# A change to a kernel

A Trainium2 kernel in raw Bass. Each change is traced through the code before it is run; then its result is given, and at the end why.

## The inputs

From the reference program:

~~~python
D_MODEL = 2048
BATCH = 1
SEQ = 256
DEPTH = 1
ATTN_WIDTH = D_MODEL // 2
ATTN_HEAD_DIM = 128
N_ATTN_HEADS = ATTN_WIDTH // ATTN_HEAD_DIM
SSM_WIDTH = D_MODEL - ATTN_WIDTH
SSM_HEAD_DIM = 64
N_SSM_HEADS = SSM_WIDTH // SSM_HEAD_DIM
N_SSM_GROUPS = 2
SSM_HEADS_PER_GROUP = N_SSM_HEADS // N_SSM_GROUPS
D_STATE = 128
SSM_CONV = 4
SSM_CHUNK = 256
SSM_CONV_CH = SSM_WIDTH + 2 * N_SSM_GROUPS * D_STATE
MOBA_BLOCK = 256
MOBA_TOPK = 3
MOBA_Q_CHUNK = 32
REL_BUCKETS = 32
REL_MAX_DIST = 128
FFN_DIM = 5632
FFN_CONV = 3
IN_COLS = 3 * ATTN_WIDTH + 2 * SSM_WIDTH + 2 * N_SSM_GROUPS * D_STATE + N_SSM_HEADS
EPS = 1e-6
D_MIX = D_MODEL
D_RWKV = D_MIX // 2
RWKV_HEAD = 64
RWKV_HEADS = D_RWKV // RWKV_HEAD
D_POOL = D_MIX - D_RWKV
POOL_WINDOWS = (2, 4, 8, 16)
N_POOL_GROUPS = len(POOL_WINDOWS)
POOL_GROUP = D_POOL // N_POOL_GROUPS
DECAY_LORA = max(32, int(round(1.8 * D_RWKV ** 0.5 / 32)) * 32)
AAA_LORA = max(32, int(round(1.8 * D_RWKV ** 0.5 / 32)) * 32)
def setup_inputs(seed=0):
    out = dict(first_inputs(seed))
    for name, value in second_inputs(seed + 1).items():
        if name != "x":
            out[name + "_2"] = value
    return out
def setup_inputs(seed=0):
    import zlib
    import numpy as np
    out = dict(_drawn_inputs(seed))
    spreads = {}
    factors = {'b_ada': 3.378,
     'norm_mix_g': 2.854,
     'attn_norm_g': 4.889,
     'conv_ssm_b': 8.0,
     'd_skip': 21.514,
     'ssm_norm_g': 4.38,
     'norm_ffn_g': 3.214,
     'conv_ffn_b': 8.0,
     'b_ada_2': 3.534,
     'w2_2': 2.808,
     'a0_2': 5.474,
     'ln_x_w_2': 5.15,
     'ln_x_b_2': 33.223,
     'pool_b_2': 21.428,
     'conv_b_2': 8.0,
     'pool_scale_2': 3.737,
     'norm2_g_2': 3.203}
    for name, (base, spread) in spreads.items():
        noise = np.random.default_rng([zlib.crc32(name.encode()), seed]).standard_normal(out[name].shape)
        drawn = base * np.exp(spread * noise) if base else spread * noise
        out[name] = jnp.asarray(drawn.astype(out[name].dtype))
    for name, factor in factors.items():
        out[name] = (out[name] * factor).astype(out[name].dtype)
    return out
~~~

## The kernel

This version passes the check below. Parts that the changes do not touch are left out, as marked.

~~~python
from contextlib import ExitStack
import numpy as np
import concourse.bass as bass
from concourse import mybir
F32 = mybir.dt.float32
F32R = mybir.dt.float32r
ALU = mybir.AluOpType
ACT = mybir.ActivationFunctionType
AX_X = mybir.AxisListType.X
P = 128
D = 2048
T = 256
KT = D // P
# ... lines 14 to 26 left out
LN_SHIFT = 20
LN2 = float(np.log(2.0))
ADA_FIRST = 32
# ... lines 30 to 41 stand in the diff
U_DN1B = U_UP1B + 4 * FFN_B
U_LORA = U_DN1B + 2 * FFN_B
U_POOL = U_LORA + LORA_TILES
# ... lines 45 to 47 left out
U_DN2A = U_UP2A + 4 * FFN_A
U_UP2B = U_DN2A + 2 * FFN_A
U_DN2B = U_UP2B + 4 * FFN_B
# ... lines 51 to 57 stand in the diff
MODS = 6 * KT
PARAMS = [("b_ada", 2 * MODS), ("mix_g", KT), ("ffn_g", KT), ("final_g", KT), ("mix_g2", KT), ("ffn_g2", KT),
          ("final_g2", KT), ("attn_g", HT), ("ssm_g", HT), ("ssm_cw", 48), ("ssm_cb", 12), ("d_skip", HT),
# ... lines 61 to 70 left out
CCOL, _n = {}, 0
for _name, _w in CONSTS:
    CCOL[_name] = _n
# ... lines 74 to 107 left out
class Steps:
    def __init__(self, eng, sem):
        self.eng, self.sem, self.off, self.k = eng, sem, 0, 0
    def add(self, ins):
        ins.then_inc(self.sem, 1)
        self.k += 1
    def settle(self):
        self.eng.wait_ge(self.sem, self.off + self.k)
    def link(self, ins):
        self.add(ins)
        self.settle()
def build_program(nc, a, out):
    with ExitStack() as ctx:
        def sem(name):
            return ctx.enter_context(nc.semaphore(name))
        def sb(stack, name, shape, dt=F32):
            return stack.enter_context(nc.sbuf_tensor(name, shape, dt))
        with ExitStack() as under:
            w_lo = sb(under, "w_lo", [P, 4, UNIT], F32R)
        w_raw = sb(ctx, "w_raw", [P, 4, UNIT])
# ... lines 128 to 134 stand in the diff
            pool_raw = sb(under, "pool_raw", [P, HT, T])
        x = sb(ctx, "x", [P, KT, T])
        h_hi = sb(ctx, "h_hi", [P, KT, T], F32R)
        h_lo = sb(ctx, "h_lo", [P, KT, T], F32R)
        par = sb(ctx, "par", [P, NPAR])
        mod = sb(ctx, "mod", [P, 2 * MODS])
        gain = sb(ctx, "gain", [P, KT])
        half_shift = sb(ctx, "half_shift", [P, 1])
        ident = sb(ctx, "ident", [P, P])
        ones = sb(ctx, "ones", [P, P])
        with ExitStack() as under:
            scan_m = sb(under, "scan_m", [P, T])
            lora_wa = sb(under, "lora_wa", [P, 2, P])
# ... lines 148 to 153 stand in the diff
            conv_y = sb(s, "conv_y", [P, 2, 4, T])
            silu_g = sb(s, "silu_g", [P, 2, T])
            prod = sb(s, "prod", [P, 2, T])
        with ExitStack() as s:
# ... lines 158 to 163 left out
            qk = sb(s, "qk", [P, 16, T])
# ... lines 165 to 168 left out
            with ExitStack() as t:
                bias = [sb(t, "bias", [P, 4, T]), bias_b]
# ... lines 171 to 183 left out
        with ExitStack() as s:
# ... lines 185 to 199 left out
            with ExitStack() as t:
# ... lines 201 to 206 left out
                tok = [sb(t, f"tok{i}", [P, 3, 2, P]) for i in range(2)]
# ... lines 208 to 215 left out
        scratch = nc.dram_tensor("bias_rows", [HEADS, 384], F32, kind="Internal")
        w_loaded = [sem(f"w_loaded{i}") for i in range(4)]
        ada_loaded = [sem(f"ada_loaded{i}") for i in range(2)]
        par_in, c_in, c2_in, x_in, relb_in = sem("par_in"), sem("c_in"), sem("c2_in"), sem("x_in"), sem("relb_in")
# ... lines 220 to 226 stand in the diff
        n_t, n_hi, n_lo = sem("n_t"), sem("n_hi"), sem("n_lo")
        x_ready = sem("x_normed")
        hid_tap, hid_silu, hid_prod, hid_hi_s, hid_lo_s = (
            sem("hid_tap"), sem("hid_silu"), sem("hid_prod"), sem("hid_hi_ready"), sem("hid_lo_ready"))
        down_evac = sem("down_evac")
        stored = sem("stored")
        con_in, wkv_con_in, pool_in = sem("con_in"), sem("wkv_con_in"), sem("pool_in")
        bias_built, bias_out, bias_in = sem("bias_built"), sem("bias_out"), [sem(f"bias_in{b}") for b in range(2)]
        lora_wa_in, lora_g_in, x_out = sem("lora_wa_in"), sem("lora_g_in"), sem("x_out")
        x_back = [sem(f"x_back{i}") for i in range(3)]
        def pcol(name, j=0, n=1, rows=P):
            return par[0:rows, PCOL[name] + j:PCOL[name] + j + n]
        def at(t3, j):
            return t3[:, bass.ds(j, 1), :].rearrange("p a t -> p (a t)")
        def col(t2, j):
            return t2[:, bass.ds(j, 1)]
        def pc(name, j):
            return par[:, bass.ds(PCOL[name] + j, 1)]
        made = {}
        def S(name):
            if name not in made:
                made[name] = sem(name)
            return made[name]
# ... lines 250 to 255 stand in the diff
            return ps[:, b, a0:a1]
        def chunk_runs(eng, c0, c1, e0, body):
            n = (c1 - c0) // 2
            if n >= 2:
                with eng.Fori(0, n) as i:
                    body(i * 2 + c0, (e0 + c0) % 2)
                    body(i * 2 + (c0 + 1), (e0 + c0 + 1) % 2)
                c0 += 2 * n
            for c in range(c0, c1):
                body(c, (e0 + c) % 2)
        def down_order(e_next):
            first = 8 * (e_next % 2)
# ... lines 268 to 270 left out
        def _(sp):
            def load_w(u, slot, first=False):
                if not first:
                    sp.wait_ge(units_used, u - 1)
                src = a["w_stream"][bass.ds(u, 1)].rearrange("a p n -> p (a n)")
                sp.dma_start(w_raw[:, slot], src).then_inc(w_loaded[slot], 16)
            def units(u0, u1):
                n = (u1 - u0) // 4
                if n >= 2:
                    with sp.Fori(0, n) as g:
                        for j in range(4):
                            load_w(4 * g + (u0 + j), (u0 + j) % 4)
# ... lines 283 to 309 stand in the diff
            for b in range(2):
                if b:
                    sp.wait_ge(n_lo, N_ATT)
                else:
                    sp.wait_ge(S("ssm_y"), 8)
                src = bass.AP(tensor=scratch, offset=b * 4 * 384, ap=[[1, P], [384, 4], [1, T]])
                sp.dma_start(bias[b][:], src).then_inc(bias_in[b], 16)
# ... lines 317 to 320 left out
            sp.dma_start(recip[:].rearrange("p a t -> p (a t)"), a["consts"][:, CCOL["recip"]:CCOL["recip"] + 1024]).then_inc(pool_in, 16)
            sp.dma_start(wcon[:], a["consts"][:, CCOL["head64"]:CCOL["tri"]]).then_inc(wkv_con_in, 16)
            def load_lora_wa(i):
                src = a["lora_wa"][2 * i:2 * i + 2].rearrange("a p n -> p a n")
                sp.dma_start(lora_wa[:], src).then_inc(lora_wa_in, 16)
            def load_lora_g(i):
                src = a["lora_g"][2 * i:2 * i + 2].rearrange("a p k n -> p a k n")
# ... lines 328 to 358 left out
        def ssm_head(pe, mm, h):
            pe.wait_ge(S("lm"), h + 1)
            j, rows = h // 2, slice(64 * (h % 2), 64 * (h % 2) + 64)
            if h % 2 == 0 and j >= 2:
                pe.wait_ge(S("ssm_y"), j - 1)
            xs = slice(64 * h, 64 * h + 64)
# ... lines 365 to 389 left out
        def wkv_pe(pe, mm, pair, i):
            head64 = wk_const("head64", P)
            both = groups(i)
            units = beside(i)
# ... lines 394 to 514 left out
            for s, g, b in both:
                pe.wait_ge(S("u"), of(i, 4, 3, s))
                for k, src, n in ((0, u_tok[s], 0), (1, tok[s][:, 2], 2)):
                    for t in range(2):
                        for h, p in enumerate(HALVES):
                            for e, rows in enumerate(HALVES):
                                last = mm(ps[rows, b + h, T + t * 64:T + t * 64 + 64], src[p, t, rows],
                                          mats[s][p, 2 * e + t, n, :], start=k == 0 and t == 0, stop=k == 1 and t == 1,
                                          skip_group_check=True)
# ... lines 524 to 544 left out
        def _(pe):
# ... lines 546 to 554 left out
            def three(o, hi, lo, r_hi, r_lo, first, last, **kw):
                mm(o, hi, r_hi, start=first, stop=False, **kw)
                mm(o, hi, r_lo, start=False, stop=False, **kw)
                return mm(o, lo, r_hi, start=False, stop=last, **kw)
            def chunk(u0, e0, n0, kind, n_all=UNITS, i0=0):
                def body(c, par_):
                    pe.wait_ge(act_evac, c + (e0 + 1))
                    pe.wait_ge(dve_evac, c + (e0 + 1))
                    for i in range(i0, 4):
                        pe.wait_ge(lo_ready, 4 * c + (u0 + i + 1))
                        pe.wait_ge(n_lo, min(n0 + (16 if kind == "tile" else 4 * i + 4), n_all))
                        w_h, w_l = w_hi[:, slot_of(i, u0) % 2], w_lo[:, slot_of(i, u0)]
# ... lines 567 to 589 left out
            def down(u0, hc0, e_next, n):
                pe.wait_ge(act_evac, e_next + 2)
                pe.wait_ge(dve_evac, e_next + 2)
                def body(b, first=False):
                    for i in range(4):
                        pe.wait_ge(hid_lo_s, 2 * b + (hc0 + i // 2 + 1))
                        pe.wait_ge(lo_ready, 4 * b + (u0 + i + 1))
                        w_h, w_l = w_hi[:, slot_of(i, u0) % 2], w_lo[:, slot_of(i, u0)]
                        for j in range(16):
                            w = slice(j * P, j * P + P)
                            o = ps[:, j // 2, (j % 2) * T:(j % 2) * T + T]
                            last = three(o, w_h[:, w], w_l[:, w], at(hid_hi, 4 * b + i),
                                         at(hid_lo, 4 * b + i), first and i == 0 and j % 2 == 0, False,
                                         skip_group_check=True)
# ... lines 604 to 610 left out
            def pair(u, n, k0, first, n0=None, ks=(0, 8)):
# ... lines 612 to 614 left out
                w_h, w_l = w_hi[:, u % 2], w_lo[:, u % 4]
# ... lines 616 to 622 left out
                if ks[1] == 8:
                    last.then_inc(units_used, 1)
            def lora_tile(i):
                u = U_LORA + i
                pe.wait_ge(lo_ready, u + 1)
                w_h, w_l = w_hi[:, u % 2], w_lo[:, u % 4]
                o = ps[:, (C_LORA + i // 2) % 2, (i % 2) * T:(i % 2) * T + T]
                for k in range(KT):
                    if i == 0:
                        pe.wait_ge(n_lo, N_H2 + k + 1)
                    w = slice(k * P, k * P + P)
                    last = three(o, w_h[:, w], w_l[:, w], h_hi[:, k], h_lo[:, k], k == 0, k == KT - 1)
# ... lines 635 to 643 stand in the diff
            for j in range(4):
                last = nc.tensor.transpose(ps[:, 0, 16 * j:16 * j + 16], dtcs[:, j // 2, (j % 2) * P:(j % 2) * P + P],
# ... lines 646 to 744 left out
        def wkv_act(act, A, hi_unit, evac, i):
            both = groups(i)
            units = [u[0] for u in beside(i)]
# ... lines 748 to 817 left out
            if i == 2:
                nc.scalar.copy(h_hi[:, 0:4], y_raw[:]).then_inc(n_hi, 4)
            for s, g, b in both:
                act.wait_ge(S("y_var"), g + 1)
                A(wtmp[s][:, 1], wtmp[s][:, 1], ACT.Ln).then_inc(S("y_ln"), 1)
            for s, g, b in both:
                act.wait_ge(S("y_ln"), g + 1)
                A(wtmp[s][:, 1], wtmp[s][:, 1], ACT.Exp, scale=-0.5).then_inc(S("y_rsqrt"), 1)
            if i >= 2:
                for s, g, b in both:
                    act.wait_ge(n_t, N_RWKV + g + 1)
                    nc.scalar.copy(h_hi[:, g], wtmp[s][:, 2]).then_inc(n_hi, 1)
        @block.scalar
        def _(act):
            A = nc.scalar.activation
            act.nop().then_inc(act_evac, 2)
            def hi(c, i, u0):
# ... lines 835 to 845 stand in the diff
                act.wait_ge(units_used, 4 * c + (u0 + 4 + 2))
            def stat(s, tiles, dst_free, down_done=None):
                act.wait_ge(n_lo, dst_free)
                for k, src in enumerate(tiles):
# ... lines 850 to 854 left out
                    A(tmp[:, q % 4], src, ACT.Square).then_inc(sq_ready, 1)
            def root(s):
                act.wait_ge(var_ready, s + 1)
                A(rstd[:, s % 2], rstd[:, s % 2], ACT.Sqrt).then_inc(root_ready, 1)
            def norm(n0, dst, shifts):
                for k in range(len(shifts)):
                    act.wait_ge(n_t, n0 + k + 1)
                    A(h_hi[:, dst + k], tmp[:, (n0 + k) % 4], ACT.Identity, bias=shifts[k]).then_inc(n_hi, 1)
            def stream(u0, e0, c0, c1, evac, u_next):
                hi(c0, 2, u0)
                hi(c0, 3, u0)
                def body(c, par_):
                    hi(c, 0, u0)
                    hi(c, 1, u0)
                    evac[0](c - 1, 1 - par_)
                    hi(c, 2, u0)
                    evac[1](c - 1, 1 - par_)
                    hi(c, 3, u0)
                    evac[2](c - 1, 1 - par_)
                chunk_runs(act, c0 + 1, c1, e0, body)
                hi(0, 0, u_next)
                for f in evac:
                    f(c1 - 1, (e0 + c1 - 1) % 2)
                hi(0, 1, u_next)
            def none(c, par_):
                pass
            xs = [x[:, k] for k in range(KT)]
            zero = [pcol("zero")] * KT
            act.wait_ge(c_in, 16)
# ... lines 884 to 895 stand in the diff
                        j = 4 * (c - 1) + i
# ... lines 897 to 918 stand in the diff
                hi(c, 2, U_IN1)
                in1_silu(c - 1, (c - 1) % 2)
                hi(c, 3, U_IN1)
                if c == 3:
                    act.wait_ge(S("dt_in"), 1)
                    A(sp_w[:, 1], sp_w[:, 1], ACT.Exp).then_inc(S("dt_exp"), 1)
# ... lines 925 to 931 stand in the diff
                A(lm[:, h % 4], lm[:, h % 4], ACT.Exp).then_inc(S("decay"), 1)
            for g in range(2):
                act.wait_ge(S("ssm_gated"), g + 1)
                stat(1 + g, [xbc[:, 4 * g + k] for k in range(4)], N_H1 + 16)
# ... lines 936 to 938 left out
            for b in range(2):
                act.wait_ge(S("logits"), b + 1)
                A(logit[b][:], logit[b][:], ACT.Exp).then_inc(S("exps"), 1)
            for b in range(2):
                act.wait_ge(S("probs_turned"), b + 1)
                nc.scalar.copy(prob_t[b][:], ps[:, 4 * b:4 * b + 4, 0:384]).then_inc(S("prob_t"), 1)
# ... lines 945 to 1234 left out
        def _(dve):
            V = nc.vector
            stt, ts, tt = V.scalar_tensor_tensor, V.tensor_scalar, V.tensor_tensor
            steps = Steps(dve, dve_step)
            dve.nop().then_inc(dve_evac, 2)
            def lo(c, i, u0):
                if absent(c, i, u0):
                    return
                slot = slot_of(i, u0)
                dve.wait_ge(hi_ready, 4 * c + (u0 + i + 1))
                tt(w_lo[:, slot], w_raw[:, slot], w_hi[:, slot % 2].bitcast(F32), ALU.subtract).then_inc(lo_ready, 1)
            def lo_unit(u):
                dve.wait_ge(hi_ready, u + 1)
                tt(w_lo[:, u % 4], w_raw[:, u % 4], w_hi[:, u % 2].bitcast(F32), ALU.subtract).then_inc(lo_ready, 1)
# ... lines 1249 to 1266 stand in the diff
            def inverse(s):
                dve.wait_ge(root_ready, s + 1)
                V.reciprocal(rstd[:, s % 2], rstd[:, s % 2]).then_inc(rstd_ready, 1)
                dve.wait_ge(rstd_ready, s + 1)
            def norm(n0, s, src, gains, shifts, dst):
                for k0 in range(0, len(src), 4):
                    dve.wait_ge(n_lo, n0 + k0)
                    for k in range(k0, k0 + 4):
                        stt(out=tmp[:, (n0 + k) % 4], in0=src[k], scalar=gains[k], in1=rstd[:, s % 2], op0=ALU.mult,
                            op1=ALU.mult).then_inc(n_t, 1)
                    for k in range(k0, k0 + 4):
                        dve.wait_ge(n_hi, n0 + k + 1)
# ... lines 1279 to 1285 stand in the diff
            def finish(c, e0, evac, u_next):
                lo(0, 0, u_next)
# ... lines 1288 to 1290 left out
            def stream(u0, e0, c0, c1, evac, p0, pairs, u_next=None):
                def some_ada(c, i, odd):
                    for q in ada_after(pairs, i):
                        ada(pairs * c + (p0 - pairs * c0 + q), (p0 + q + pairs * (odd - c0)) % 2)
                for i in range(4):
                    if i >= 2:
                        lo(c0, i, u0)
                    some_ada(c0, i, c0 % 2)
                def body(c, par_):
                    lo(c, 0, u0)
                    some_ada(c, 0, (par_ - e0) % 2)
                    lo(c, 1, u0)
                    evac[0](c - 1, 1 - par_)
                    some_ada(c, 1, (par_ - e0) % 2)
                    lo(c, 2, u0)
                    evac[1](c - 1, 1 - par_)
                    some_ada(c, 2, (par_ - e0) % 2)
                    lo(c, 3, u0)
                    evac[2](c - 1, 1 - par_)
                    some_ada(c, 3, (par_ - e0) % 2)
                chunk_runs(dve, c0 + 1, c1, e0, body)
                if u_next is not None:
                    finish(c1 - 1, e0, evac, u_next)
# ... lines 1314 to 1321 left out
                pass
            xs = [x[:, k] for k in range(KT)]
# ... lines 1324 to 1344 stand in the diff
                            last = stt(out=xbc[:, j, d:T], in0=ps[:, 4 * par_ + i, 0:T - d],
                                       scalar=pcol("ssm_cw", 4 * j + 3 - d), in1=xbc[:, j, d:T], op0=ALU.mult,
                                       op1=ALU.add)
                            if d == 3 and i == 3:
                                last.then_inc(dve_evac, 1)
                            else:
# ... lines 1351 to 1363 stand in the diff
                NA = sp_w[:, 4, 0:1]
                dve.wait_ge(S("dt_exp"), 2)
                steps.link(ts(SV, EV, 2.0, None, ALU.add))
                steps.link(V.reciprocal(SV, SV))
# ... lines 1368 to 1370 left out
                for k in range(8, 0, -1):
                    steps.link(stt(out=EV, in0=EV, scalar=1.0 / (2 * k + 1), in1=S2, op0=ALU.add, op1=ALU.mult))
                steps.link(stt(out=EV, in0=EV, scalar=1.0, in1=SV, op0=ALU.add, op1=ALU.mult))
                steps.link(ts(XV, XV, 0.0, None, ALU.max))
                steps.link(stt(out=dtcs[:, 0], in0=EV, scalar=2.0, in1=XV, op0=ALU.mult, op1=ALU.add))
# ... lines 1376 to 1395 stand in the diff
            dve.wait_ge(S("cb"), 1)
            dve.wait_ge(con_in, 48)
# ... lines 1398 to 1433 left out
            head_y(SSM_HEADS - 1)
            dve.wait_ge(S("ssm_y"), 8)
# ... lines 1436 to 1447 stand in the diff
                for i in range(4):
                    h = 4 * b + i
                    stt(out=logit[b][:, i, 0:T], in0=ps[:, h, 0:T], scalar=P ** -0.5, in1=bias[b][:, i, ::-1],
# ... lines 1451 to 1460 left out
            for b in range(2):
                dve.wait_ge(S("exps"), b + 1)
                V.tensor_reduce(att_s[b][:, 0:4], logit[b][:, :, 0:T], AX_X, ALU.add)
                steps.link(V.tensor_reduce(att_s[b][:, 4:8], logit[b][:, :, T:384], AX_X, ALU.add))
                steps.link(V.reciprocal(att_r[b][:], att_s[b][:]))
                for q, (o, n) in enumerate(((0, T), (T, P))):
# ... lines 1467 to 1472 stand in the diff
            def add_to_x(u0, gate0):
                def f(c, par_):
                    chunk_done(c, u0)
                    for i in range(4):
                        last = stt(out=at(x, 4 * c + i), in0=bank(4 * par_ + i), scalar=col(mod, 4 * c + (gate0 + i)),
                                   in1=at(x, 4 * c + i), op0=ALU.mult, op1=ALU.add)
                    last.then_inc(dve_evac, 1)
                return (f, none, none)
            def hidden(e0, hc0, par_name):
                def taps(c, par_):
                    dve.wait_ge(act_evac, c + (e0 + 3))
# ... lines 1484 to 1496 left out
                def rest(c, par_):
                    dve.wait_ge(hid_hi_s, c + (hc0 + 1))
                    tt(hid_lo[:, bass.ds(2 * c, 2)], prod[:], hid_hi[:, bass.ds(2 * c, 2)].bitcast(F32),
                       ALU.subtract).then_inc(hid_lo_s, 1)
                return (taps, product, rest)
            def down(u0, n, gate0, p0, pairs, e_next, done, u_next=None):
# ... lines 1503 to 1512 left out
                else:
                    with dve.Fori(1, n // 4) as b:
# ... lines 1515 to 1522 stand in the diff
                    if k % 4 == 3:
                        last.then_inc(down_evac, 1)
# ... lines 1525 to 1532 stand in the diff
            norm(N_F1, 4, xs, gains_of(SCALE_F, "ffn_g"), [mod[:, SHIFT_F + k:SHIFT_F + k + 1] for k in range(KT)], 0)
            ev = hidden(UP1A, 0, "fcw")
            stream(U_UP1A, UP1A, 0, 8, ev, 80, 2)
# ... lines 1536 to 1565 left out
            dve.nop().then_inc(S("mu1"), 1)
            steps.add(ts(ka1[:], pcol("k_a", 0, HT), -1.0, 1.0, ALU.mult, ALU.add))
            steps.add(V.memset(half_shift[:], 0.5 * LN_SHIFT * LN2))
            var(6, D)
# ... lines 1570 to 1576 stand in the diff
                for i in tiles:
                    dst, n = ((wa_in, P), (g_in[:, 0], P), (g_in[:, 1], 32))[i]
                    last = stt(out=dst[0:n, 1:T], in0=ps[0:n, c % 2, (i % 2) * T:(i % 2) * T + T - 1],
                               scalar=pcol("mu_tail", i, rows=n), in1=dst[0:n, 1:T], op0=ALU.mult, op1=ALU.add)
                last.then_inc(dve_evac, 1)
            def pool_group(j):
                g, c = 3 - j, C_POOL + j
                dve.nop().then_inc(dve_evac, 1)
                dve.wait_ge(act_evac, c + 3)
                k = slice(2 * g, 2 * g + 2)
                src, dst = u_pool, pool_t
                for m in range(g + 1):
# ... lines 1589 to 1591 left out
                    src, dst = dst, (pool_t2 if dst is pool_t else pool_t)
                steps.link(tt(dst[:, k], src[:, k], recip[:, g].unsqueeze(1).to_broadcast([P, 2, T]), ALU.mult))
                tt(u_pool[:, k], dst[:, k], u_pool[:, k], ALU.subtract).then_inc(S("pool_means"), 1)
            def rkv_evac(i, n):
                c, u = rkv_chunk(i, n)
                dve.wait_ge(act_evac, c + 3)
# ... lines 1598 to 1601 left out
                last.then_inc(dve_evac, 1)
            def add_half(j):
                dve.wait_ge(units_used, U_OUT2 + j + 3)
                for s in range(2):
                    k = 2 * (j % 8) + s
                    last = stt(out=x[:, k], in0=ps[:, (OUT2 + j) % 2, s * T:s * T + T],
# ... lines 1608 to 1616 stand in the diff
            lo_unit(U_POOL)
            lora_evac((0, 1), C_LORA)
# ... lines 1619 to 1640 stand in the diff
                    for k in range(HT):
                        ts(pool_raw[:, k], ps[:, 2 + k // 2, (k % 2) * T:(k % 2) * T + T], pcol("pool_b", k), pcol("pool_s", k),
                           ALU.add, ALU.mult).then_inc(n_t, 1)
            dve.wait_ge(wkv_con_in, 32)
            dve.wait_ge(n_t, N_RWKV)
            dve.nop().then_inc(S("wk_free"), 2)
# ... lines 1647 to 1649 left out
            for j in (5, 6, 7):
                lo_unit(U_OUT2 + (7, 8, 9)[j - 5])
                add_half(j)
            for j in range(8):
# ... lines 1654 to 1660 stand in the diff
                 [mod[:, MODS + SHIFT_F + k:MODS + SHIFT_F + k + 1] for k in range(KT)], 0)
            ev = hidden(UP2A, FFN_A + FFN_B, "fcw2")
            stream(U_UP2A, UP2A, 0, 8, ev, 176, 2)
# ... lines 1664 to 1674 left out
        def _(pool):
# ... lines 1676 to 1686 left out
            def load_ada(pair, slot):
                pool.wait_ge(ada_done, pair - 1)
                src = a["ada_stream"][bass.ds(pair, 1)].rearrange("a p n -> p (a n)")
# ... lines 1690 to 1701 left out
def _units(w):
    k, n = w.shape
    return w.reshape(k // 512, 4, P, n // 512, 512).transpose(3, 0, 2, 1, 4).reshape(-1, P, UNIT)
# ... lines 1705 to 1707 left out
def _tile_units(w):
    full = np.zeros((D, 512), w.dtype)
    full[:, :w.shape[1]] = w
    return full.reshape(KT, P, 4, P).transpose(2, 1, 0, 3).reshape(4, P, UNIT)
# ... lines 1712 to 1715 left out
def lay_out(i):
    w_in, w_in2 = i["w_in"][0], i["w_in_2"][0]
    g_first = _ffn_order(np.arange(FFN), np.arange(FFN, 2 * FFN))
    g_second = _ffn_order(np.arange(FFN, 2 * FFN), np.arange(FFN))
    def ffn(up, dn, order):
# ... lines 1721 to 1728 stand in the diff
              + [_pair_units(w_in2[:, 1024 * n + 256 * j:1024 * n + 256 * j + 256]) for j in range(4) for n in range(3)]
              + [_pair_units(i["w_out_2"][0][WIDTH:]), _pair_units(i["w_out_2"][0][:WIDTH])]
# ... lines 1731 to 1733 left out
    ada = [i[n][0].T.reshape(MODS, P, D)
# ... lines 1735 to 1782 left out
~~~

## The check

Each version is built for the chip and then run in the instruction-level simulator with its race detector on. The run must end, and the outputs must be finite and agree with the reference within bounds. A version can fail by a data race, a semaphore race, a deadlock, NaN or inf, wrong values, a read of memory that it has not written, or a refusal by the build. The simulator fills memory that was never written with NaN and refuses most reads of bytes that still belong to an earlier tile. The race detector takes semaphore waits and drains, with what follows from them, as order. Queue order serves between TensorE's matmuls and transposes, except in the row-tile case below; on another engine it does not order a compute instruction's write after an earlier compute instruction's read, whatever the distance. It also counts as data races, when nothing orders them, two engines on one PSUM bank and 32-partition quadrant, reads included; two matmuls from different row tiles of one tiling mode into one bank and quadrant; and two Pool instructions in which different Q7 cores both read or both write the same 16 partitions, the cores being counted from each operand's start partition. A wait on an engine's compute instruction covers its earlier compute instructions. Most reads of SBUF or PSUM bytes last written under another tensor's name are refused, padding included.

## Change 1, to the kernel above

~~~diff
--- before.py
+++ after.py
@@ -30,12 +30,13 @@
 WKV_ADA = 170
 FFN_A, FFN_B = 12, 10
 UNIT = 2048
-IN1, OUT1, UP1A, UP1B = 0, 12, 16, 28
-C_LORA, C_POOL, C_RKV, OUT2, UP2A, UP2B = 38, 40, 44, 56, 72, 84
+IN1, OUT1, UP1A, UP1B = 2, 10, 14, 26
+C_LORA, C_POOL, C_RKV, OUT2, UP2A, UP2B = 36, 38, 42, 54, 70, 82
 FIRST_IN1 = 3
 LORA_TILES = 3
-U_IN1 = -FIRST_IN1
-U_OUT1 = U_IN1 + 48
+U_QK = 0
+U_IN1 = U_QK + KT - FIRST_IN1
+U_OUT1 = U_IN1 + 32
 U_UP1A = U_OUT1 + 16
 U_DN1A = U_UP1A + 4 * FFN_A
 U_UP1B = U_DN1A + 2 * FFN_A
@@ -51,7 +52,7 @@
 UNITS = U_DN2B + 2 * FFN_B
 assert UNITS % 4 == 0 and U_UP2A % 4 == 0
 def absent(c, i, u0):
-    return isinstance(c, int) and c == 0 and (u0, i) in {(U_IN1, 0), (U_IN1, 1), (U_IN1, 2)}
+    return isinstance(c, int) and c == 0 and u0 == U_IN1 and i < FIRST_IN1
 def slot_of(i, u0):
     return (u0 + i) % 4
 SHIFT_M, SCALE_M, GATE_M, SHIFT_F, SCALE_F, GATE_F = (KT * i for i in range(6))
@@ -128,7 +129,6 @@
         w_hi = sb(ctx, "w_hi", [P, 2, UNIT], F32R)
         ada_raw = sb(ctx, "ada_raw", [P, 2, D])
         ada_c = sb(ctx, "ada_c", [P, D])
-        ada_sum = sb(ctx, "ada_sum", [P, 1])
         with ExitStack() as under:
             rk_a = sb(under, "rk_a", [P, 4, T])
             y_raw = sb(under, "y_raw", [P, 4, T])
@@ -148,6 +148,8 @@
         rstd = sb(ctx, "rstd", [P, 2, T])
         tmp = sb(ctx, "tmp", [P, 4, T])
         ps = ctx.enter_context(nc.psum_tensor("ps", [P, 8, 512], F32))
+        with ExitStack() as s:
+            first_raw = sb(s, "first_raw", [P, 4, D])
         with ExitStack() as s:
             hid_hi = sb(s, "hid_hi", [P, 2 * FFN_A, T], F32R)
             hid_lo = sb(s, "hid_lo", [P, 2 * FFN_A, T], F32R)
@@ -220,7 +222,8 @@
         hi_ready, lo_ready = sem("hi_ready"), sem("lo_ready")
         units_used = sem("units_used")
         act_evac, dve_evac = sem("act_evac"), sem("dve_evac")
-        ada_done, mod_done, c_ready = sem("ada_done"), sem("mod_done"), sem("c_ready")
+        ada_done, c_ready = sem("ada_done"), sem("c_ready")
+        first_loaded = [sem(f"first_loaded{i}") for i in range(4)]
         dve_step = sem("dve_step")
         sq_ready, sq_used, var_ready, root_ready, rstd_ready = (
             sem("sq_ready"), sem("sq_used"), sem("var_ready"), sem("root_ready"), sem("rstd_ready"))
@@ -250,6 +253,8 @@
         STATS = [16, 4, 4, 8, 16, 16, 16, 16, 16]
         sq_base = [sum(STATS[:i]) for i in range(len(STATS) + 1)]
         N_H1, N_SSM, N_ATT, N_F1, N_H2, N_POOL, N_RWKV, N_F2 = 0, 16, 24, 32, 48, 64, 72, 80
+        def first_pair(q):
+            return (SHIFT_M, SCALE_M)[q % 2] + q // 2
         def ada_after(pairs, i):
             return range(pairs - 4 + i, pairs - 3 + i) if 0 <= pairs - 4 + i < pairs else ()
         def bank(b, a0=0, a1=T):
@@ -283,27 +288,29 @@
                     u0 += 4 * n
                 for u in range(u0, u1):
                     load_w(u, u % 4)
+            def load_first_ada(q):
+                if q >= 4:
+                    sp.wait_ge(ada_done, q - 3)
+                src = a["ada_stream"][first_pair(q)]
+                sp.dma_start(first_raw[:, q % 4], src).then_inc(first_loaded[q % 4], 16)
             sp.dma_start(ada_c[:], a["c"].partition_broadcast(P)).then_inc(c_in, 16)
-            def load_first_ada(q, slot, first=False):
-                if not first:
-                    sp.wait_ge(ada_done, q - 3)
-                src = a["ada_stream"][bass.ds(q, 1)].rearrange("a p n -> p (a n)")
-                sp.dma_start(w_raw[:, slot], src).then_inc(w_loaded[slot], 16)
-            for q in range(4):
-                load_first_ada(q, q, True)
             sp.dma_start(par[:], a["params"]).then_inc(par_in, 16)
+            load_first_ada(0)
+            load_first_ada(1)
+            sp.dma_start(ones[:], a["consts"][:, CCOL["ones"]:CCOL["ones"] + P]).then_inc(con_in, 16)
             sp.dma_start(x[:], a["x_t"]).then_inc(x_in, 16)
+            load_first_ada(2)
+            load_first_ada(3)
+            load_w(U_QK, 0, True)
+            load_w(U_QK + 1, 1, True)
             sp.dma_start(ident[:], a["consts"][:, CCOL["ident"]:CCOL["ident"] + P]).then_inc(con_in, 16)
-            sp.dma_start(ones[:], a["consts"][:, CCOL["ones"]:CCOL["ones"] + P]).then_inc(con_in, 16)
             sp.dma_start(tri[:], a["consts"][:, CCOL["tri"]:CCOL["tri"] + T]).then_inc(con_in, 16)
             sp.dma_start(relb[:], a["rel_bias"]).then_inc(relb_in, 16)
-            with sp.Fori(1, ADA_FIRST // 4) as b:
-                for i in range(4):
-                    load_first_ada(4 * b + i, i)
-            for i in range(4):
-                sp.wait_ge(ada_done, ADA_FIRST - 3 + i)
-                load_w(i, i, True)
-            units(4, U_OUT1 + 4)
+            for k in range(2, KT):
+                load_first_ada(2 * k)
+                load_first_ada(2 * k + 1)
+                load_w(U_QK + k, k % 4, k < 4)
+            units(KT, U_OUT1 + 4)
             sp.wait_ge(bias_built, 1)
             sp.dma_start(scratch.ap(), bias_row[:]).then_inc(bias_out, 16)
             sp.wait_ge(bias_out, 16)
@@ -635,9 +642,18 @@
                 last.then_inc(units_used, 1)
             pe.wait_ge(con_in, 48)
             stat(0)
+            for k in range(KT):
+                pe.wait_ge(n_lo, N_H1 + k + 1)
+                pe.wait_ge(lo_ready, U_QK + k + 1)
+                w_h, w_l = w_hi[:, k % 2], w_lo[:, k % 4]
+                for j in range(16):
+                    w = slice(j * P, j * P + P)
+                    last = three(ps[:, j // 2, (j % 2) * T:(j % 2) * T + T], w_h[:, w], w_l[:, w], h_hi[:, k], h_lo[:, k],
+                                 k == 0 and j % 2 == 0, False, skip_group_check=True)
+                last.then_inc(units_used, 1)
             chunk(U_IN1, IN1, N_H1, "tile", i0=FIRST_IN1)(0, 0)
-            chunk_runs(pe, 1, 10, IN1, chunk(U_IN1, IN1, N_H1, "cols"))
-            chunk_runs(pe, 10, 12, IN1, chunk(U_IN1, IN1, N_H1, "tok"))
+            chunk_runs(pe, 1, 6, IN1, chunk(U_IN1, IN1, N_H1, "cols"))
+            chunk_runs(pe, 6, 8, IN1, chunk(U_IN1, IN1, N_H1, "tok"))
             pe.wait_ge(act_evac, OUT1 + 2)
             pe.wait_ge(dve_evac, OUT1 + 2)
             pe.wait_ge(S("decays"), 1)
@@ -835,11 +851,11 @@
                 if absent(c, i, u0):
                     return
                 slot = slot_of(i, u0)
-                act.wait_ge(w_loaded[slot], 16 * c + 16 * ((u0 + i) // 4 + 1 + ADA_FIRST // 4))
+                act.wait_ge(w_loaded[slot], 16 * c + 16 * ((u0 + i) // 4 + 1))
                 act.wait_ge(units_used, 4 * c + (u0 + i + 1))
                 nc.scalar.copy(w_hi[:, slot % 2], w_raw[:, slot]).then_inc(hi_ready, 1)
             def hi_unit(u):
-                act.wait_ge(w_loaded[u % 4], 16 * (u // 4 + 1 + ADA_FIRST // 4))
+                act.wait_ge(w_loaded[u % 4], 16 * (u // 4 + 1))
                 act.wait_ge(units_used, u + 1)
                 nc.scalar.copy(w_hi[:, u % 2], w_raw[:, u % 4]).then_inc(hi_ready, 1)
             def chunk_done(c, u0):
@@ -884,12 +900,22 @@
             A(ada_c[:], ada_c[:], ACT.Silu).then_inc(c_ready, 1)
             act.wait_ge(x_in, 16)
             stat(0, xs, 0)
+            hi_unit(U_QK)
+            hi_unit(U_QK + 1)
             root(0)
-            act.wait_ge(par_in, 16)
-            norm(N_H1, 0, [mod[:, SHIFT_M + k:SHIFT_M + k + 1] for k in range(KT)])
+            for k in range(KT):
+                act.wait_ge(n_t, N_H1 + k + 1)
+                A(h_hi[:, k], tmp[:, k % 4], ACT.Identity, bias=mod[:, SHIFT_M + k:SHIFT_M + k + 1]).then_inc(n_hi, 1)
+                if k:
+                    hi_unit(U_QK + k + 1)
+            act.wait_ge(units_used, U_QK + KT + 2)
+            for e in range(2):
+                nc.scalar.copy(qk[:, 8 * e:8 * e + 4].rearrange("p (b a) t -> p b (a t)", b=2),
+                               ps[:, 4 * e:4 * e + 2, :]).then_inc(act_evac, 1)
             def in1_evac(c, par_):
                 chunk_done(c, U_IN1)
                 if c == 0:
+                    act.wait_ge(units_used, U_IN1 + 7)
                     act.nop().then_inc(act_evac, 1)
                 elif c < 4:
                     for i in range(4):
@@ -897,22 +923,17 @@
                         last = A(xbc[:, j], bank(4 * par_ + i), ACT.Identity, bias=pcol("ssm_cb", j),
                                  scale=pcol("ssm_cw", 4 * j + 3))
                     last.then_inc(act_evac, 1)
-                elif c < 8:
+                elif c < 6:
                     j = 4 * (c - 4)
-                    nc.scalar.copy(qk[:, j:j + 2], ps[:, 4 * par_:4 * par_ + 2, 0:T]).then_inc(act_evac, 1)
-                elif c < 10:
-                    j = 4 * (c - 8)
                     A(z_ssm[:, j:j + 4], ps[:, 4 * par_:4 * par_ + 4, 0:T], ACT.Silu).then_inc(act_evac, 1)
                 else:
-                    o = 512 * (c - 10)
+                    o = 512 * (c - 6)
                     nc.scalar.copy(v_tok[:, 0, o:o + 512], ps[:, 4 * par_, :]).then_inc(act_evac, 1)
             def in1_silu(c, par_):
                 if 1 <= c < 4:
-                    act.wait_ge(dve_evac, c + 3)
+                    act.wait_ge(dve_evac, c + (IN1 + 3))
                     A(xbc[:, 4 * (c - 1):4 * c], xbc[:, 4 * (c - 1):4 * c], ACT.Silu).then_inc(S("xbc_silu"), 1)
-            for i in range(4):
-                hi(0, i, U_IN1)
-            for c in range(1, 12):
+            for c in range(1, 8):
                 hi(c, 0, U_IN1)
                 hi(c, 1, U_IN1)
                 in1_evac(c - 1, (c - 1) % 2)
@@ -925,7 +946,7 @@
                     act.wait_ge(par_in, 16)
                     A(sp_w[:, 4, 0:1], pcol("a_log", rows=16), ACT.Exp).then_inc(S("dt_exp"), 1)
             hi(0, 0, U_OUT1)
-            in1_evac(11, 1)
+            in1_evac(7, 1)
             hi(0, 1, U_OUT1)
             for h in range(SSM_HEADS):
                 act.wait_ge(S("decay_diff"), h + 1)
@@ -1249,18 +1270,17 @@
             def chunk_done(c, u0):
                 dve.wait_ge(units_used, 4 * c + (u0 + 4 + 2))
             def ada(pair, slot):
-                dve.wait_ge(mod_done, pair)
                 dve.wait_ge(ada_loaded[slot], 8 * pair - 8 * slot - 8 * (ADA_FIRST - 2))
-                ada_sums(pair, ada_raw[:, slot])
-            def ada_sums(pair, rows):
+                ada_sum(pair, ada_raw[:, slot])
+            def ada_sum(pair, rows):
                 stt(out=rows, in0=rows, scalar=1.0, in1=ada_c[:], op0=ALU.mult, op1=ALU.mult,
-                    accum_out=ada_sum[:, 0:1]).then_inc(ada_done, 1)
-                dve.wait_ge(ada_done, pair + 1)
-                tt(col(mod, pair), ada_sum[:, 0:1], pc("b_ada", pair), ALU.add).then_inc(mod_done, 1)
-            def first_ada(pair, b, slot):
-                dve.wait_ge(mod_done, pair)
-                dve.wait_ge(w_loaded[slot], 16 * b + 16)
-                ada_sums(pair, w_raw[:, slot])
+                    accum_out=col(mod, pair)).then_inc(ada_done, 1)
+            def first_ada(q):
+                dve.wait_ge(first_loaded[q % 4], 16 * (q // 4 + 1))
+                ada_sum(first_pair(q), first_raw[:, q % 4])
+            def mod_bias(m0, n):
+                dve.wait_ge(ada_done, m0 + n)
+                steps.link(tt(mod[:, m0:m0 + n], mod[:, m0:m0 + n], pcol("b_ada", m0, n), ALU.add))
             def var(s, width, b=0):
                 dve.wait_ge(sq_used, sq_base[s + 1])
                 ts(rstd[:, s % 2], bank(b), 1.0 / width, EPS, ALU.mult, ALU.add).then_inc(var_ready, 1)
@@ -1279,7 +1299,7 @@
                         stt(out=h_lo[:, dst + k], in0=tmp[:, (n0 + k) % 4], scalar=shifts[k],
                             in1=h_hi[:, dst + k].bitcast(F32), op0=ALU.add, op1=ALU.subtract).then_inc(n_lo, 1)
             def gains_of(scale0, name):
-                dve.wait_ge(mod_done, scale0 + KT)
+                mod_bias(scale0 - KT, 2 * KT)
                 steps.link(stt(out=gain[:], in0=mod[:, scale0:scale0 + KT], scalar=1.0, in1=pcol(name, 0, KT),
                                op0=ALU.add, op1=ALU.mult))
                 return [gain[:, k:k + 1] for k in range(KT)]
@@ -1324,21 +1344,42 @@
             zero = [pcol("zero")] * KT
             dve.wait_ge(c_ready, 1)
             dve.wait_ge(par_in, 16)
-            with dve.Fori(0, ADA_FIRST // 4) as b:
-                for i in range(4):
-                    first_ada(4 * b + i, b, i)
+            steps.link(ts(gain[:], pcol("b_ada", SCALE_M, KT), 1.0, None, ALU.add))
+            for q in range(4):
+                first_ada(q)
             var(0, D)
             inverse(0)
-            norm(N_H1, 0, xs, gains_of(SCALE_M, "mix_g"), [mod[:, SHIFT_M + k:SHIFT_M + k + 1] for k in range(KT)], 0)
+            for k in range(KT):
+                if k >= 2:
+                    first_ada(2 * k)
+                    first_ada(2 * k + 1)
+                dve.wait_ge(ada_done, 2 * k + 2)
+                m, g = slice(SHIFT_M + k, SHIFT_M + k + 1), slice(k, k + 1)
+                steps.add(tt(mod[:, m], mod[:, m], pcol("b_ada", SHIFT_M + k), ALU.add))
+                steps.add(stt(out=gain[:, g], in0=mod[:, SCALE_M + k:SCALE_M + k + 1], scalar=gain[:, g], in1=pcol("mix_g", k),
+                              op0=ALU.add, op1=ALU.mult))
+                steps.settle()
+                if k >= 4:
+                    dve.wait_ge(n_lo, N_H1 + k - 3)
+                stt(out=tmp[:, k % 4], in0=x[:, k], scalar=gain[:, g], in1=rstd[:, 0], op0=ALU.mult,
+                    op1=ALU.mult).then_inc(n_t, 1)
+                lo_unit(U_QK + k)
+                dve.wait_ge(n_hi, N_H1 + k + 1)
+                stt(out=h_lo[:, k], in0=tmp[:, k % 4], scalar=mod[:, m], in1=h_hi[:, k].bitcast(F32), op0=ALU.add,
+                    op1=ALU.subtract).then_inc(n_lo, 1)
+            lo(0, FIRST_IN1, U_IN1)
+            dve.wait_ge(units_used, U_QK + KT + 2)
+            for e in range(2):
+                V.tensor_copy(qk[:, 8 * e + 4:8 * e + 8].rearrange("p (b a) t -> p b (a t)", b=2),
+                              ps[:, 4 * e + 2:4 * e + 4, :]).then_inc(dve_evac, 1)
             def in1_evac(c, par_):
                 chunk_done(c, U_IN1)
                 if c == 0:
                     steps.link(ts(sp_w[:, 0], ps[0:16, 4 * par_ + FIRST_IN1, 0:T], pcol("dt_bias", rows=16), None, ALU.add))
                     stt(out=sp_w[:, 1], in0=sp_w[:, 0], scalar=-1.0, in1=sp_w[:, 0], op0=ALU.mult,
                         op1=ALU.min).then_inc(S("dt_in"), 1)
-                    dve.nop().then_inc(dve_evac, 1)
                 elif c < 4:
-                    dve.wait_ge(act_evac, c + 3)
+                    dve.wait_ge(act_evac, c + (IN1 + 3))
                     for d in range(1, 4):
                         for i in range(4):
                             j = 4 * (c - 1) + i
@@ -1351,13 +1392,10 @@
                                 steps.add(last)
                         if d < 3:
                             steps.settle()
-                elif c < 8:
-                    j = 4 * (c - 4) + 2
-                    V.tensor_copy(qk[:, j:j + 2], ps[:, 4 * par_ + 2:4 * par_ + 4, 0:T]).then_inc(dve_evac, 1)
-                elif c < 10:
+                elif c < 6:
                     dve.nop().then_inc(dve_evac, 1)
                 else:
-                    o = 512 * (c - 10)
+                    o = 512 * (c - 6)
                     V.tensor_copy(v_tok[:, 1, o:o + 512], ps[:, 4 * par_ + 1, :]).then_inc(dve_evac, 1)
             def softplus():
                 XV, EV, SV, S2 = (sp_w[:, i] for i in range(4))
@@ -1376,20 +1414,28 @@
                 steps.link(ts(SV, dtcs[:, 0], NA, -1.0, ALU.mult, ALU.mult))
                 steps.link(V.memset(S2, 1.0))
                 V.tensor_tensor_scan(dtcs[:, 1], S2, SV, 0.0, ALU.mult, ALU.add).then_inc(S("decays"), 1)
-            for c in range(12):
-                lo(c, 0, U_IN1)
-                lo(c, 1, U_IN1)
-                if c:
-                    in1_evac(c - 1, (c - 1) % 2)
-                ada(32 + 3 * c, (c + 0) % 2)
-                lo(c, 2, U_IN1)
-                ada(33 + 3 * c, (c + 1) % 2)
-                lo(c, 3, U_IN1)
-                ada(34 + 3 * c, (c + 2) % 2)
-                if c == 5:
+            pair = ADA_FIRST
+            def next_ada(n=1):
+                nonlocal pair
+                for _ in range(n):
+                    ada(pair, pair % 2)
+                    pair += 1
+            in1_ada = ((0, 0, 0, 1), (1, 1, 1, 1), (0, 1, 1, 1), (0, 1, 1, 1), (0, 1, 1, 1), (1, 1, 1, 1), (0, 1, 0, 1),
+                       (1, 1, 1, 1))
+            for c in range(8):
+                for i in range(4):
+                    if c:
+                        lo(c, i, U_IN1)
+                    if c and i == 1:
+                        in1_evac(c - 1, (c - 1) % 2)
+                    if c == 1 and i == 2:
+                        dve.wait_ge(units_used, U_IN1 + 7)
+                        dve.nop().then_inc(dve_evac, 1)
+                    next_ada(in1_ada[c][i])
+                if c == 6:
                     softplus()
             lo(0, 0, U_OUT1)
-            in1_evac(11, 1)
+            in1_evac(7, 1)
             lo(0, 1, U_OUT1)
             dve.wait_ge(S("dt_turned"), 1)
             V.tensor_copy(dt_tok[:].rearrange("p a h -> p (a h)"), ps[:, 0, 0:64]).then_inc(S("dt_tok"), 1)
@@ -1436,12 +1482,15 @@
             for g in range(2):
                 tt(xbc[:, 4 * g:4 * g + 4], xbc[:, 4 * g:4 * g + 4], z_ssm[:, 4 * g:4 * g + 4],
                    ALU.mult).then_inc(S("ssm_gated"), 1)
+            next_ada()
             var(1, 512)
+            next_ada()
             var(2, 512)
             inverse(1)
             inverse(2)
             norm(N_SSM, 1, [xbc[:, k] for k in range(4)], [pcol("ssm_g", k) for k in range(4)], zero, HT)
             norm(N_SSM + 4, 2, [xbc[:, 4 + k] for k in range(4)], [pcol("ssm_g", 4 + k) for k in range(4)], zero, HT + 4)
+            next_ada(2)
             for b in range(2):
                 dve.wait_ge(S("scores"), b + 1)
                 dve.wait_ge(bias_in[b], 16)
@@ -1467,6 +1516,8 @@
                     last = tt(logit[b][:, :, o:o + n], logit[b][:, :, o:o + n],
                               att_r[b][:, 4 * q:4 * q + 4].unsqueeze(2).to_broadcast([P, 4, n]), ALU.mult)
                 last.then_inc(S("probs"), 1)
+            next_ada(4)
+            assert pair == 64
             var(3, WIDTH)
             inverse(3)
             norm(N_ATT, 3, [qk[:, k] for k in range(HT)], [pcol("attn_g", k) for k in range(HT)], zero, 0)
@@ -1515,8 +1566,9 @@
                         body(b, 0)
                 if u_next is not None:
                     lo(0, 0, u_next)
+                if done % 8 == 4:
+                    mod_bias(gate0, KT)
                 dve.wait_ge(units_used, u0 + n + 2)
-                dve.wait_ge(mod_done, gate0 + KT)
                 for k, j in enumerate(down_order(e_next)):
                     last = stt(out=x[:, j], in0=ps[:, j // 2, (j % 2) * T:(j % 2) * T + T], scalar=mod[:, gate0 + j:gate0 + j + 1],
                                in1=x[:, j], op0=ALU.mult, op1=ALU.add)
@@ -1525,8 +1577,8 @@
                 if u_next is not None:
                     lo(0, 1, u_next)
                 dve.wait_ge(down_evac, done)
-            dve.wait_ge(mod_done, GATE_M + KT)
-            stream(U_OUT1, OUT1, 0, 4, add_to_x(U_OUT1, GATE_M), 68, 3, U_UP1A)
+            mod_bias(GATE_M, KT)
+            stream(U_OUT1, OUT1, 0, 4, add_to_x(U_OUT1, GATE_M), 64, 4, U_UP1A)
             dve.wait_ge(dve_evac, UP1A + 2)
             var(4, D)
             inverse(4)
@@ -1570,7 +1622,7 @@
             inverse(6)
             norm(N_H2, 6, xs, gains_of(MODS + SCALE_M, "mix_g2"),
                  [mod[:, MODS + SHIFT_M + k:MODS + SHIFT_M + k + 1] for k in range(KT)], 0)
-            def next_ada(pair):
+            def one_ada(pair):
                 ada(pair, pair % 2)
             def lora_evac(tiles, c):
                 dve.wait_ge(act_evac, c + 3)
@@ -1608,9 +1660,10 @@
                                scalar=mod[:, MODS + GATE_M + k:MODS + GATE_M + k + 1], in1=x[:, k], op0=ALU.mult, op1=ALU.add)
                 last.then_inc(dve_evac, 1)
             def first_add(j):
+                if j == 0:
+                    mod_bias(MODS + GATE_M, KT)
                 if j in (0, 2, 4):
                     dve.wait_ge(x_back[j // 2], 16)
-                    dve.wait_ge(mod_done, MODS + GATE_M + KT)
                 add_half(j)
             pair = 157
             lo_unit(U_LORA + 2)
@@ -1619,22 +1672,22 @@
             lo_unit(U_POOL + 1)
             lora_evac((2,), C_LORA + 1)
             lo_unit(U_POOL + 2)
-            next_ada(pair)
+            one_ada(pair)
             lo_unit(U_POOL + 3)
             dve.wait_ge(pool_in, 32)
             pool_group(0)
             for j in range(1, 4):
                 lo_unit(U_POOL + 2 * j + 2)
-                next_ada(pair + 2 * j - 1)
+                one_ada(pair + 2 * j - 1)
                 lo_unit(U_POOL + 2 * j + 3)
                 pool_group(j)
-                next_ada(pair + 2 * j)
+                one_ada(pair + 2 * j)
             for n in range(3):
                 lo_unit(U_RKV + 2 * n + 2)
-                next_ada(pair + 7 + 2 * n)
+                one_ada(pair + 7 + 2 * n)
                 lo_unit(U_RKV + 2 * n + 3)
                 rkv_evac(0, n)
-                next_ada(pair + 8 + 2 * n)
+                one_ada(pair + 8 + 2 * n)
                 if n == 1:
                     dve.wait_ge(x_out, 16)
                     dve.wait_ge(S("pooled"), 1)
@@ -1654,7 +1707,7 @@
                 lo_unit(U_OUT2 + 10 + j)
                 add_half(8 + j)
                 if j < 6:
-                    next_ada(WKV_ADA + j)
+                    one_ada(WKV_ADA + j)
             var(7, D, 7)
             inverse(7)
             norm(N_F2, 7, xs, gains_of(MODS + SCALE_F, "ffn_g2"),
@@ -1721,8 +1774,8 @@
         u = _units(up[:, order])
         d = dn.reshape(FT, P, D)
         return [u[:4 * FFN_A], d[:2 * FFN_A], u[4 * FFN_A:], d[2 * FFN_A:]]
-    stream = ([_tile_units(w_in[:, 5632:])[:4 - FIRST_IN1], _units(w_in[:, 3072:4096]), _units(w_in[:, 5120:5632]),
-               _units(w_in[:, :2048]), _units(w_in[:, 4096:5120]), _units(w_in[:, 2048:3072]), _units(i["w_out"][0])]
+    stream = ([w_in[:, :2048].reshape(KT, P, D), _tile_units(w_in[:, 5632:])[:4 - FIRST_IN1], _units(w_in[:, 3072:4096]),
+               _units(w_in[:, 5120:5632]), _units(w_in[:, 4096:5120]), _units(w_in[:, 2048:3072]), _units(i["w_out"][0])]
               + ffn(i["w_up"][0], i["w_down"][0], g_first)
               + [_tile_units(w_in2[:, 3072:3360])[:LORA_TILES]]
               + [_pair_units(w_in2[:, 3360 + 256 * g:3616 + 256 * g]) for g in (3, 2, 1, 0)]
~~~

### Trace

1. The diff, hunk by hunk.
   - Constants: IN1=2, OUT1=10, UP1A=14 and so on, each 2 lower from OUT1 on; U_QK=0, U_IN1=13, U_OUT1=45. `absent` is reworded.
   - SBUF: `ada_sum` goes; `first_raw` [P,4,2048] arrives in its own closed stack.
   - Semaphores: `mod_done` goes; `first_loaded[0..3]` arrive.
   - `first_pair` is added.
   - SP: first ada rows go to `first_raw`, interleaved with 16 QK units.
   - PE: a 16-unit QK loop over all 8 banks; IN1 shrinks to 8 chunks.
   - ACT: `w_loaded` counts lose ADA_FIRST//4; interleaved norm, `hi_unit`, QK evacuation.
   - DVE: the sum goes straight into `mod`, `mod_bias` adds the bias later; interleaved norm, QK evacuation, new ada schedule, moved `softplus`.
   - Host: the stream layout is reordered.

2. Do unit numbers match the stream? Host order is 16 QK units, 1 dt unit, 8 units (3072:4096), 4 (5120:5632), 8 (4096:5120), 8 (2048:3072): 45. U_IN1+3=16 is dt, chunk c holds units 13+4c to 16+4c, and chunk 7 ends at 44. U_OUT1=45, the value before (-3+48), so later slots keep their phase. Chunks 1-3 are xbc, 4-5 z, 6-7 v, matching `in1_evac`. Closed.

3. Are the weight slots safe? `load_w(u)` waits `units_used` u-1 and `hi_unit(u)` waits u+1. The count carries an offset of 2, as `chunk_done` (4c+u0+6) shows. Unit 16 takes slot 0, fifth load: `16 * (16 // 4 + 1)` = 80, and units 0..14 are finished. Its `w_hi` slot 0 was last used by unit 14. `lo` on DVE follows `hi_ready`, so `w_lo` slot 0 (unit 12) is free too. The first loads into slots 0..3 need no wait, because `w_raw` has no ada rows now.

4. Does the prologue deadlock? SP issues q=0..3 and units 0, 1 without waits. Trip k=2 waits ada_done 1 and 2, which DVE gives before `var(0, D)`. ACT does `hi_unit` 0 and 1, then `root(0)`. DVE k=0 gives n_t 1, `lo_unit(0)`, then waits n_hi 1, which ACT gives without needing PE. ACT k=1 then does `hi_unit(2)`, waiting units_used 3: unit 0, needing n_lo 1 and lo_ready 1, both from DVE k=0.
   Middle, k=12: SP waits ada_done 21 and 22, reached at DVE k=10 and 11; unit 12 waits units_used 11, units 0..8, whose DVE work lies at k<=8.
   Last, k=15: SP waits ada_done 27 and 28 (DVE k=13) and units_used 14. ACT's `hi_unit(16)` follows its k=15 activation, so n_hi 16 is already given. No cycle.

5. `first_raw` reuse: the load of q waits ada_done q-3, which is row q-4 consumed. `first_loaded[q%4]` is expected at 16*(q//4+1), with one load outstanding per slot. DMA writes those bytes under that name before DVE reads them.

6. The stack of `first_raw` closes, so later stacks share its 32 KiB. Could `qk` overwrite a live row? `qk` is written only after units_used 18, hence after n_lo 16, which follows every `first_ada` on DVE. Of that stack, `xbc`, `sp_w` and `v_tok` come later still. The places of `tri` and `relb`, loaded by DMA at the start, are in left-out lines.

7. Values. `first_pair(q)` sends even q to column q//2, odd q to 16+q//2. After ada_done 2k+2 the shift gets its bias; gain is (sum + (b+1))*mix_g, from the link on `gain`. `steps.settle()` precedes the use, and ACT reads the shift after n_t. The Trainium skill's VectorE page warns that a same-engine read of a fresh [P,1] scalar goes stale without a semaphore; the settle and ada_done waits are exactly that. ACT's removed par_in wait is implied: n_t comes from DVE after its own par_in wait.

8. `tmp[k % 4]`: var(0) waited all squares used; from k=4 the wait n_lo k-3 covers the DVE read, and n_hi covers ACT's.

9. PSUM. DVE reads bank 0 in `var` before giving n_lo 1, so QK starts afterwards. `start` is set for k==0 and even j only: it clears the bank, then the odd tile finds clear bits and overwrites, as the PSUM page of the Trainium skill describes. ACT empties banks 4e, 4e+1 and DVE 4e+2, 4e+3: tiles 8e..8e+3 and 8e+4..8e+7. Shapes are [P,2,512] on both sides.

10. Evacuation counts. Both semaphores begin at 2, QK makes 4. Chunk 0 (bank 3) waits 3, covering banks 0-3; chunk 1 waits 4; chunk 2 waits 5, chunk 0's increment. Could the chunk 0 nop fire before the second QK copy finishes? The new waits `U_IN1 + 7` = 20 mean unit 17 is done, and PE reached it only after both counts were 4. No cycle: unit 17 does not need 5. OUT1+2=12 = 2+2+8.

11. `ada` lost its self-waits. Could DVE's chunk 4 nop overtake chunk 3's last stt? `chunk_done` for chunk 4 needs `lo(4, 3)`, issued after that stt and awaited by PE, so it is complete. Chunk 0's PSUM read was settled by `steps.link`. Taps, product and rest still pass through ACT, rest via `hid_hi_s`; the tap lines are partly left out.

12. Ada counts: 1+4+3+3+3+4+2+4=24 gives 56, then 1+1+2+4 gives 64, the assert. OUT1 does 4x4 to 79, and UP1A starts at 80. The alternating slot is q%2, as pool's pairs expect, and ada_loaded for pair 32 wants 16. `nonlocal pair` binds the enclosing local, and the other helper became `one_ada`.

13. `mod_bias` ranges: 32..47 before OUT1; 48..79 in gains; 80..95 in the first down; 96..127, 128..143, 144..175, 176..191 likewise. A down gives 4 `down_evac`, so done 4 and 12 take the bias once per layer, assuming the call values run 4, 8, 12, 16 on unseen lines. Each range waits `ada_done` m0+n first.

14. `softplus` at c=6 needs dt_exp 2, given by ACT at c=3; PE needs "decays" only after chunk 7. No cycle.

15. Every printed suspicion closes. The riskiest new access is the nop increments beside the QK evacuation, closed by `units_used, U_IN1 + 7`; what stays uncertain is whether an unseen early write shares bytes with `first_raw`. The forecast is a pass.

Verdict before the run: it passes the check (chance of passing: 75 in 100).

### Result

The version passed the check. It also gave the right result on a Trainium2 chip.

## Why change 1 passed

A near version failed with a semaphore race:

~~~text
SemaphoreRace: Activation (I-12159) increments semaphore 114:act_evac from 4 to 5 and is not ordered after PE (I-1298)'s wait for it >= 4, which can be met by Activation (I-12151) (incremented it to 4) and also by this update: on hardware the wait may pass after either.
~~~

From that version to this one:

~~~diff
--- before.py
+++ after.py
@@ -916,4 +916,5 @@
                 chunk_done(c, U_IN1)
                 if c == 0:
+                    act.wait_ge(units_used, U_IN1 + 7)
                     act.nop().then_inc(act_evac, 1)
                 elif c < 4:
@@ -1378,5 +1379,4 @@
                     stt(out=sp_w[:, 1], in0=sp_w[:, 0], scalar=-1.0, in1=sp_w[:, 0], op0=ALU.mult,
                         op1=ALU.min).then_inc(S("dt_in"), 1)
-                    dve.nop().then_inc(dve_evac, 1)
                 elif c < 4:
                     dve.wait_ge(act_evac, c + (IN1 + 3))
@@ -1429,4 +1429,7 @@
                     if c and i == 1:
                         in1_evac(c - 1, (c - 1) % 2)
+                    if c == 1 and i == 2:
+                        dve.wait_ge(units_used, U_IN1 + 7)
+                        dve.nop().then_inc(dve_evac, 1)
                     next_ada(in1_ada[c][i])
                 if c == 6:
~~~

The tightest place is the hand-over from the QK evacuation to the new chunk 0. Two ACT copies raise `act_evac` from 2 to 4, and chunk 1 on PE waits for at least 4 (`c + (e0 + 1)` with c=1, IN1+1=3). Chunk 0's evacuation on ACT copies nothing; it is a bare `act.nop().then_inc(act_evac, 1)` taking the count to 5.

In the near version ACT waits only `chunk_done(0, U_IN1)`, which is `units_used` at 19: unit 16, chunk 0's only unit, is done. PE may not yet have passed chunk 1's wait for 4, and nothing orders the nop after the second copy, whose increment that wait counts. The message says exactly this: the step from 4 to 5 is not ordered after PE's wait for 4, which either update can meet. The rule comes from the message and the check.

Now `act.wait_ge(units_used, U_IN1 + 7)` waits for 20, so unit 17, chunk 1's first, is done. PE issues that unit after its wait for 4, so the nop follows the wait. DVE's nop, moved out of the c == 0 branch behind the same wait, gets the same order for `dve_evac`. It does not deadlock: unit 17 needs counts of 4 only, and DVE issues `lo(1, 0)` and `lo(1, 1)` before its wait.

The trace in hindsight. The forecast was right. Step 10 decided it: it put 20 on unit 17 and tied that to PE's wait for 4. Its question, whether the nop could "fire before the second QK copy finishes", names the harm behind the message: the nop's increment meeting PE's wait for 4 in place of the second copy's, which the same line closes. Step 11's "Chunk 0's PSUM read was settled by `steps.link`" stands: the link does settle that read. Step 4 is false in one detail, "reached at DVE k=10 and 11": `ada_done` 21 and 22 count rows 20 and 21, and DVE takes both at k=10. This leaves its conclusion of no cycle as it is. The pass settles, in the simulator and in value on the chip, the doubt in steps 6 and 15 about `first_raw` sharing bytes with early writes. Step 13 rested on unseen call values of `done`, and step 6 on left-out places.

To carry over. When a chunk's evacuation becomes a bare nop increment on a counting semaphore, check that it is ordered after the consumer's wait for the previous count or after the increments which that wait counts, for instance by waiting on work that the consumer issues after that wait.
